# A change to a kernel

A Trainium2 kernel in Tile. Each change is traced through the code before it is run; then its result is given, and at the end why.

## The inputs

From the reference program:

~~~python
D_MODEL = 1024
BATCH = 1
SEQ = 256
DEPTH = 1
N_MIXERS = 4
RMS_EPS = 1e-6
N_MOD = 6
SB_HEADS = 16
SB_HEAD_DIM = D_MODEL // SB_HEADS
SB_QBLOCK = 128
GLA_HEADS = 4
GLA_DK = D_MODEL // (2 * GLA_HEADS)
GLA_DV = D_MODEL // GLA_HEADS
GLA_GATE_RANK = 16
GLA_GATE_TAU = 16.0
GLA_CHUNK = 64
GLA_IN = 2 * GLA_HEADS * GLA_DK + 2 * GLA_HEADS * GLA_DV + GLA_GATE_RANK
CONV_WIDTH = 3
DIL_PATTERNS = ((128, 1), (512, 4), (2048, 16))
DIL_GROUPS = len(DIL_PATTERNS)
DIL_HEADS = 8
DIL_HEAD_DIM = 64
DIL_QBLOCK = 128
MOE_GROUPS = 4
MOE_PER_GROUP = 8
MOE_EXPERTS = MOE_GROUPS * MOE_PER_GROUP
MOE_TOPK = 2
MOE_D_FF = D_MODEL // 2
MOE_BLOCK = 128
N_SB = (DEPTH + 3) // N_MIXERS
N_GLA = (DEPTH + 2) // N_MIXERS
N_CONV = (DEPTH + 1) // N_MIXERS
N_DIL = DEPTH // N_MIXERS
DEPTH_2 = 2
HEAD_DIM = 64
Q_BLOCK = 128
NEG_INF = -1e30
A_HEADS = 8
A_LATENT = 256
IDX_HEADS = 8
IDX_DIM = 64
TOPK_MAX = 256
B_HEADS = 4
C_HEADS = 16
REL_BUCKETS = 32
REL_MAX_DIST = 128
PEER_HEADS = 8
def setup_inputs(seed=0):
    out = dict(first_inputs(seed))
    for name, value in second_inputs(seed + 1).items():
        if name != "x":
            out[name + "_2"] = value
    return out
def setup_inputs(seed=0):
    import zlib
    import numpy as np
    out = dict(_drawn_inputs(seed))
    spreads = {}
    factors = {'ada_b': 3.432,
     'norm_g': 3.775,
     'moe_b_grp': 8.0,
     'moe_b_exp': 8.0,
     'norm_mix_2': 5.2,
     'norm_ffn_2': 4.685,
     'norm_final_2': 2.81,
     'a_kv_norm_2': 8.0,
     'b_subln_2': 8.0}
    for name, (base, spread) in spreads.items():
        noise = np.random.default_rng([zlib.crc32(name.encode()), seed]).standard_normal(out[name].shape)
        drawn = base * np.exp(spread * noise) if base else spread * noise
        out[name] = __import__('jax').numpy.asarray(drawn.astype(out[name].dtype))
    for name, factor in factors.items():
        out[name] = (out[name] * factor).astype(out[name].dtype)
    return out
~~~

## The kernel

This version passes the check below. Parts that the changes do not touch are left out, as marked.

~~~python
from contextlib import ExitStack
import numpy as np
import concourse.bass as bass
import concourse.bacc as bacc
import concourse.tile as tile
from concourse import mybir
F32 = mybir.dt.float32
F32R = mybir.dt.float32r
BF16 = mybir.dt.bfloat16
U32 = mybir.dt.uint32
I32 = mybir.dt.int32
AF = mybir.ActivationFunctionType
ALU = mybir.AluOpType
AX = mybir.AxisListType
PSUM = bass.MemoryType.PSUM
DRAM = bass.MemoryType.DRAM
P = 128
T = 256
D = 1024
NC = 8
EPS = 1e-6
NEG = -1e30
LOW = -3e38
SLOT = 2048
SB_H = 16
NE = 32
FF = 512
CAP = 64
EC = 4
EV_QI, EV_KI, EV_CKV, EV_QA, EV_QB, EV_KB, EV_VB = 0, 512, 640, 904, 1416, 1928, 2440
NT = 128
N_SPILL = 64
CONST = ["anti", "ge", "cum", "m_sb", "m_c"]
SMALL = [("ident", P), ("iota", P), ("one", P), ("strict", P), ("c1", 8), ("c2", 8), ("ng0", 8), ("ng1", 8), ("nm0", 8), ("nm1", 8),
         ("nf0", 8), ("nf1", 8), ("moe_br", 36), ("bf", 16), ("ab1", 48), ("ab2", 48), ("ab3", 48)]
SMALL_N = sum(w for _, w in SMALL)
class Ctx:
    pass
def const_arrays():
# ... lines 40 to 61 left out
    bucket = np.where(delta >= 0, bucket, 32)
    buckets = (np.arange(33)[:, None] == bucket[None, :]).astype(np.float32)
    return fixed, {"k_consts": consts, "k_buckets": buckets}
def setup(tc, ctx, aps):
    k = Ctx()
    k.tc, k.nc, k.a = tc, tc.nc, aps
    nc = tc.nc
    k.n, k.flip, k.lo = 0, False, ("dve", "pool", "dve", "pool")
    k.set, k.load, k.users = None, None, []
    k.bg, k.bgn = [], 0
    k.const = ctx.enter_context(tc.tile_pool(name="const", bufs=1))
    k.small = ctx.enter_context(tc.tile_pool(name="small", bufs=4))
    k.dram = ctx.enter_context(tc.tile_pool(name="dram", bufs=1, space=DRAM))
    k.xd = k.dram.tile([P, 2, D], F32, name="x_dram")
    k.gd = [k.dram.tile([P, D], F32, name=f"gate_dram{l}") for l in range(2)]
    k.g1d = k.dram.tile([P, D], F32, name="g1_dram")
    k.hh = k.const.tile([P, NC, T], F32R, name="hh")
    k.hl = k.const.tile([P, NC, T], F32R, name="hl")
    sm = k.const.tile([P, SMALL_N], F32, name="smalls")
    nc.sync.dma_start(sm, aps["k_small"])
    off = 0
    for n, w in SMALL:
        setattr(k, n, sm[:, off:off + w])
        off += w
    return k
def load_consts(k, pool):
    kc = tmp(k, pool, [P, len(CONST) * P], "kc", bufs=1)
    k.nc.sync.dma_start(kc, k.a["k_consts"])
    for i, n in enumerate(CONST):
        setattr(k, n, kc[:, i * P:(i + 1) * P])
def banks(k, name, **tags):
    k.tags = tags
    return k.tc.tile_pool(name="ps" + name, bufs=1, space=PSUM)
def bank(k, tag="w"):
    k.n += 1
    return k.pp.tile([P, 512], F32, name=f"{tag}{k.n}", tag=tag, bufs=k.tags[tag])
def wtile(k, shape, name, pool=None):
    k.n += 1
    n = int(np.prod(shape))
    t = (pool or k.ws).tile([P, k.slot], F32, name=f"{name}{k.n}", tag="ws")
    v = t[:, :n]
    if len(shape) == 2:
        v = v.rearrange("p (a b) -> p a b", a=shape[0])
    return v
def tmp(k, pool, shape, name, dt=F32, tag=None, bufs=None):
    k.n += 1
    return pool.tile(shape, dt, name=f"{name}{k.n}", tag=tag or name, bufs=bufs)
def split(k, pool, src, name, lo_eng="dve", bufs=2):
    nc = k.nc
    shape = list(src.shape)
    hi = tmp(k, pool, shape, name + "h", F32R, bufs=bufs)
    lo = tmp(k, pool, shape, name + "l", F32R, bufs=bufs)
    nc.scalar.copy(hi, src)
    if lo_eng == "dve":
        nc.vector.tensor_tensor(lo, src, hi, ALU.subtract)
    else:
        nc.gpsimd.tensor_tensor(lo, src, hi, ALU.subtract)
    return hi, lo
def load_split(k, w, c0, n, name):
    t = wtile(k, (NC, n), name)
    k.nc.sync.dma_start(t, w[:, c0:c0 + n].rearrange("(c p) n -> p c n", p=P))
    advance(k, k.bgn)
    out = []
    for q in range(4):
        hi, lo = split(k, k.wsp, t[:, 2 * q:2 * q + 2, :], "wsp", k.lo[q], bufs=4)
        out += [(hi[:, c, :], lo[:, c, :]) for c in range(2)]
    return out
def mm3(k, out, lhs, rhs, st):
    mm = k.nc.tensor.matmul
    mm(out, lhs[0], rhs[0], start=st, stop=True, skip_group_check=True)
    mm(out, lhs[0], rhs[1], start=False, stop=True, skip_group_check=True)
    mm(out, lhs[1], rhs[0], start=False, stop=True, skip_group_check=True)
SETS = {AF.Exp: "natural_log_exp_and_others", AF.Ln: "natural_log_exp_and_others", AF.Silu: "silu_and_others"}
def after(k, ins, prev):
    k.tc.add_manual_dep(ins.ins, prev.ins.name,
                        mybir.DependencyInfo(mybir.DependencyClass.NoSync, mybir.DependencyReason.DATA),
                        reason="table set order")
def act(k, out, in_, func, exact=False, **kw):
    want = "natural_log" if exact else SETS[func]
    if k.set != want:
        ld = k.nc.scalar.preload_act_table_set(want)
        for p in k.users:
            after(k, ld, p)
        k.set, k.load, k.users = want, ld, []
    ins = k.nc.scalar.activation(out, in_, func, **kw)
    after(k, ins, k.load)
    k.users.append(ins)
    return ins
def silu_cond(k, pool, c_cols, n, name):
    ca = pool.tile([P, NC, n], F32, name=name)
    k.nc.vector.memset(ca, 0.0)
    act(k, ca[:, :, 0], c_cols, AF.Silu)
    return ca
def ada_vec(k, l, v, rows=None, pe=False, part=4, get=None):
    nc = k.nc
    cond, w, bias, mod = k.cond[l], k.a[f"ada{l}"], k.ab[l], k.mod[l]
    for n in range(2):
        n0 = v * D + n * 512
        bcol = bias[:, v * NC + 4 * n:v * NC + 4 * n + 4]
        acc = tmp(k, k.aw, [P, 512], "adaacc", bufs=1)
        ps = bank(k, "a") if pe else None
        for kc in range(NC):
            if kc % part == 0:
                if kc:
                    yield
                wt = get() if get else wtile(k, (part, 512), "ada")
                nc.sync.dma_start(wt, w[kc * P:(kc + part) * P, n0:n0 + 512].rearrange("(c p) n -> p c n", p=P))
            c = kc % part
            if pe:
# ... lines 171 to 178 left out
        ps = bank(k)
# ... lines 180 to 194 left out
def advance(k, n=None):
    while k.bg and (n is None or n > 0):
        if next(k.bg[0], 0) == 0:
            k.bg.pop(0)
        elif n is not None:
            n -= 1
# ... lines 201 to 215 left out
def row_rstd(k, x, scratch):
    nc = k.nc
    ss = tmp(k, k.small, [P, 2], "rss")
    for th in range(2):
        k.users.append(nc.scalar.activation(scratch[:, th, :], x[:, th, :], AF.Square, accum_out=ss[:, th:th + 1]))
    return rstd_of(k, ss, D, [P, 2], "rrow")
def norm_T(k, g, sc, sh, pre=None):
    nc = k.nc
    gs = tmp(k, k.small, [P, NC], "ngs")
    nc.vector.scalar_tensor_tensor(gs, sc, 1.0, g, op0=ALU.add, op1=ALU.mult)
    xs = tmp(k, k.nw, [P, 2, D], "xs", bufs=1)
    r = row_rstd(k, k.x, xs)
    if pre is not None:
        gb = tmp(k, k.nw, [P, D], "gb", bufs=1)
        nc.sync.dma_start(gb, pre.partition_broadcast(P))
        ss = tmp(k, k.small, [P, 2], "rsg")
        for th in range(2):
            nc.vector.tensor_mul(k.x[:, th, :], k.x[:, th, :], gb)
            k.users.append(nc.scalar.activation(xs[:, th, :], k.x[:, th, :], AF.Square, accum_out=ss[:, th:th + 1]))
        nc.vector.tensor_mul(ss, ss, r)
        nc.vector.tensor_mul(ss, ss, r)
        r1, r = r, rstd_of(k, ss, D, [P, 2], "rrow2")
        nc.vector.tensor_mul(r, r, r1)
    for th in range(2):
        nc.vector.tensor_scalar_mul(xs[:, th, :], k.x[:, th, :], r[:, th:th + 1])
    if pre is not None:
        for th in range(2):
            nc.scalar.activation(k.x[:, th, :], k.x[:, th, :], AF.Copy, scale=r1[:, th:th + 1])
    for dp in range(4):
        ps = bank(k)
        for j in range(2):
            for th in range(2):
                nc.tensor.transpose(ps[:, j * T + th * P:j * T + th * P + P],
                                    xs[:, th, (2 * dp + j) * P:(2 * dp + j + 1) * P], k.ident)
        for j in range(2):
            dc = 2 * dp + j
            h = tmp(k, k.nw, [P, T], "hT", bufs=3)
            nc.scalar.activation(h, ps[:, j * T:(j + 1) * T], AF.Identity, bias=sh[:, dc:dc + 1], scale=gs[:, dc:dc + 1])
            nc.vector.tensor_copy(k.hh[:, dc, :], h)
            nc.vector.tensor_tensor(k.hl[:, dc, :], h, k.hh[:, dc, :], ALU.subtract)
    return gs, xs
def proj_psum(k, w, c0, n=256):
    parts = load_split(k, w, c0, n, "wT")
    ps = bank(k)
    for kc in range(NC):
        hi, lo = parts[kc]
        for i in range(n // P):
            cs = slice(i * P, (i + 1) * P)
            mm3(k, ps[:, i * T:(i + 1) * T], (hi[:, cs], lo[:, cs]), (k.hh[:, kc, :], k.hl[:, kc, :]), kc == 0 and i == 0)
    return ps[:, :n // P * T]
def proj_T(k, w, c0, n, dst, scale=1.0):
    src = proj_psum(k, w, c0, n).rearrange("p (m t) -> p m t", t=T)
    k.nc.scalar.activation(dst, src, AF.Copy, scale=scale)
def proj_rows(k, w, c0, n, dst):
    nc = k.nc
    parts = load_split(k, w, c0, n, "wR")
    ps = bank(k)
    for kc in range(NC):
        for th in range(2):
            ts = slice(th * P, (th + 1) * P)
            mm3(k, ps[:, th * 256:th * 256 + n], (k.hh[:, kc, ts], k.hl[:, kc, ts]), parts[kc], kc == 0 and th == 0)
    nc.scalar.copy(dst, ps.rearrange("p (h n) -> p h n", h=2)[:, :, :n])
def few_psum(k, pool, w, c0, n):
    nc = k.nc
    parts = load_split(k, w, c0, n, "wF")
    pt = bank(k)
    for kc in range(NC):
        mm3(k, pt[:n, :T], parts[kc], (k.hh[:, kc, :], k.hl[:, kc, :]), kc == 0)
    rT = tmp(k, pool, [n, T], f"few{n}", bufs=1)
    nc.scalar.copy(rT, pt[:n, :T])
    ps = bank(k)
    for th in range(2):
        nc.tensor.transpose(ps[:, th * n:(th + 1) * n], rT[:, th * P:(th + 1) * P], k.ident[:n, :n])
    return ps[:, :2 * n]
def out_proj(k, oT, w, gate):
    nc = k.nc
    for q in range(4):
        parts = load_split(k, w, q * 256, 256, "wO")
        ps = bank(k)
# ... lines 295 to 303 left out
def evac_split(k, pair, i, src):
    k.nc.scalar.copy(pair[0][:, i, :], src)
    k.nc.vector.tensor_tensor(pair[1][:, i, :], src, pair[0][:, i, :], ALU.subtract)
def acc_to_x(k, acc, gate, pool):
    nc = k.nc
    for th in range(2):
        for n in range(2):
            y = tmp(k, pool, [P, 512], "ya", bufs=2)
            nc.vector.tensor_mul(y, acc[th][n], gate[:, n * 512:(n + 1) * 512])
            nc.vector.tensor_add(k.x[:, th, n * 512:(n + 1) * 512], k.x[:, th, n * 512:(n + 1) * 512], y)
def final_norm(k, gvec, dst):
    nc = k.nc
    r = row_rstd(k, k.x, tmp(k, k.nw, [P, 2, D], "xs", bufs=1))
    gb = tmp(k, k.nw, [P, D], "gb", bufs=1)
    nc.sync.dma_start(gb, gvec.partition_broadcast(P))
    for th in range(2):
        nc.vector.scalar_tensor_tensor(dst[:, th, :], k.x[:, th, :], r[:, th:th + 1], gb, op0=ALU.mult, op1=ALU.mult)
def masks(k, pool):
    for n in ("ident", "m_sb", "m_c"):
        t = tmp(k, pool, [P, P], n + "_b", BF16, bufs=1)
        k.nc.vector.tensor_copy(t, getattr(k, n))
        setattr(k, n + "_b", t)
def sb_attention(k, gate, between):
    nc, a = k.nc, k.a
    w = a["sb_w_in"]
    with k.tc.tile_pool(name="sb", bufs=2) as pool:
        qT = pool.tile([P, 8, T], F32, name="sb_qT", tag="sb_q", bufs=1)
        kT = pool.tile([P, 8, T], F32, name="sb_kT", tag="sb_k", bufs=1)
        v = pool.tile([P, 2, D], F32, name="sb_v", bufs=1)
        e = pool.tile([P, SB_H, 384], F32, name="sb_e", bufs=1)
        zs = pool.tile([P, SB_H, 384], F32, name="sb_z", bufs=1)
        mm = lambda o, l, r, st, **kw: nc.tensor.matmul(o, l, r, start=st, stop=True, skip_group_check=True, **kw)
        for g in range(4):
            proj_T(k, w, g * 256, 256, qT[:, 2 * g:2 * g + 2, :], scale=0.125)
            proj_T(k, w, D + g * 256, 256, kT[:, 2 * g:2 * g + 2, :])
            for h in range(4 * g, 4 * g + 4):
                pr, b = h // 2, 64 * (h % 2)
                z = bank(k, "s")
                mm(z[:, :T], kT[b:b + 64, pr, :P], qT[b:b + 64, pr, :], True)
                mm(z[:, T:T + P], kT[b:b + 64, pr, P:], qT[b:b + 64, pr, P:], False)
                mm(z[:, :P], k.ident_b, k.m_sb_b, False)
                mm(z[:, T:T + P], k.ident_b, k.m_sb_b, False)
                nc.vector.tensor_scalar_min(e[:, h, :], z[:, :384], 40.0)
                nc.scalar.copy(zs[:, h, :], z[:, :384])
            act(k, e[:, 4 * g:4 * g + 4, :], e[:, 4 * g:4 * g + 4, :], AF.Exp)
        for g in range(8):
            act(k, e[:, 2 * g:2 * g + 2, :], e[:, 2 * g:2 * g + 2, :], AF.Ln, exact=True, bias=1.0)
        oT = [pool.tile([P, 8, T], F32R, name=f"sb_oT{i}", tag=t, bufs=1) for i, t in enumerate(("sb_q", "sb_k"))]
        for g in range(4):
            proj_rows(k, w, 2 * D + g * 256, 256, v[:, :, g * 256:(g + 1) * 256])
            for pr in range(2 * g, 2 * g + 2):
                po = bank(k, "o")
                for j in range(2):
                    h, b = 2 * pr + j, 64 * j
                    sp = e[:, h, :]
                    nc.vector.tensor_tensor(sp, zs[:, h, :], sp, ALU.max)
                    c = bank(k, "s")
                    mm(c[:, :T], k.ge, sp[:, :T], True)
                    mm(c[:, P:T], k.one, sp[:, T:], False)
                    mm(c[:, T:T + P], k.ge, sp[:, T:], False)
                    nc.vector.tensor_tensor(zs[:, h, :], zs[:, h, :], c[:, :384], ALU.subtract)
                    at = sp
                    act(k, at, zs[:, h, :], AF.Exp)
                    vh = slice(h * 64, (h + 1) * 64)
                    mm(po[b:b + 64, :T], v[:, 0, vh], at[:, :T], True, tile_position=(0, b))
                    mm(po[b:b + 64, P:T], v[:, 1, vh], at[:, T:], False, tile_position=(0, b))
                evac_split(k, oT, pr, po[:, :T])
        between()
        out_proj(k, oT, a["sb_w_out"], gate)
def moe_route(k, pool):
    nc, a = k.nc, k.a
    ps = few_psum(k, pool, a["moe_wr"], 0, 36)
    one = lambda shape, name, dt=F32: tmp(k, pool, shape, name, dt, bufs=1)
# ... lines 377 to 382 left out
    for th in range(2):
# ... lines 384 to 401 left out
    for th in range(2):
# ... lines 403 to 425 left out
    M = one([P, 2, NE], "moeM")
# ... lines 427 to 430 left out
    pr = bank(k)
    mm = lambda o, l, r, st: nc.tensor.matmul(o, l, r, start=st, stop=True, skip_group_check=True)
# ... lines 433 to 444 left out
def moe_round(k, pool, Wd, rk, gs, sh, xs, gate):
    nc, a = k.nc, k.a
    acc = [[bank(k, "o") for n in range(2)] for th in range(2)]
    for ch in range(NE // EC):
        S = tmp(k, pool, [P, 2, EC, CAP], "moeS", F32R)
        Sw = tmp(k, pool, [P, 2, EC, CAP], "moeSw")
        es = slice(ch * EC, (ch + 1) * EC)
        for th in range(2):
# ... lines 453 to 464 left out
        for pr in range(EC // 2):
            e0 = ch * EC + pr * 2
            ws = {}
            for nm in ("g", "u"):
                for j in range(2):
                    for hf in range(2):
                        t = wtile(k, (4, FF), "moe" + nm)
                        nc.sync.dma_start(t, a["moe_" + nm][e0 + j, hf * 512:(hf + 1) * 512, :].rearrange(
                            "(c p) f -> p c f", p=P))
                        ws[nm, j, hf] = t
            for j in range(2):
                for hf in range(2):
                    t = wtile(k, (2, D), "moed", k.ws2)
                    nc.sync.dma_start(t, a["moe_d"][e0 + j, hf * 256:(hf + 1) * 256, :].rearrange(
                        "(c p) f -> p c f", p=P))
                    ws["d", j, hf] = t
            pgu = {}
            for nm in ("g", "u"):
                pgu[nm] = bank(k)
                for kc in range(NC):
                    for j in range(2):
                        c0 = pr * P + j * CAP
                        nc.tensor.matmul(pgu[nm][j * CAP:(j + 1) * CAP, :], hg[:, kc, c0:c0 + CAP],
                                         ws[nm, j, kc // 4][:, kc % 4, :], start=kc == 0, stop=kc == NC - 1,
                                         skip_group_check=True, tile_position=(0, j * CAP))
            sg = tmp(k, pool, [P, FF], "moesg")
# ... lines 491 to 498 left out
            for th in range(2):
                nc.tensor.transpose(pw[:, th * P:(th + 1) * P],
                                    Sw[:, th].rearrange("p e c -> p (e c)")[:, pr * P:(pr + 1) * P], k.ident)
            SwT = tmp(k, pool, [P, 2, P], "moeSwT")
            nc.scalar.copy(SwT.rearrange("p h t -> p (h t)"), pw[:, :T])
            od = tmp(k, pool, [P, 2, 512], "moeod")
            for n in range(2):
                po = bank(k)
                for kc in range(4):
                    for j in range(2):
                        nc.tensor.matmul(po[j * CAP:(j + 1) * CAP, :], aT[:, kc, j * CAP:(j + 1) * CAP],
                                         ws["d", j, kc // 2][:, kc % 2, n * 512:(n + 1) * 512],
                                         start=kc == 0, stop=kc == 3, skip_group_check=True,
                                         tile_position=(0, j * CAP))
                if n == 0:
                    nc.vector.tensor_copy(od[:, n, :], po)
                else:
                    nc.scalar.copy(od[:, n, :], po)
            first, last = ch == 0 and pr == 0, ch == NE // EC - 1 and pr == EC // 2 - 1
            for th in range(2):
                for n in range(2):
                    nc.tensor.matmul(acc[th][n], SwT[:, th, :], od[:, n, :], start=first, stop=last)
    acc_to_x(k, acc, gate, pool)
def moe(k, gs, sh, xs_f, gate, ahead):
    nc = k.nc
    with k.tc.tile_pool(name="moe", bufs=2) as pool:
        M, Wd, rk, cnt = moe_route(k, pool)
        xs = split(k, pool, xs_f, "moexs", bufs=1)
        cm = tmp(k, pool, [P, 1], "moecm", bufs=1)
        nc.vector.tensor_reduce(cm, cnt, AX.X, ALU.max)
        over = tmp(k, pool, [P, 3], "moeover", bufs=1)
        for r in range(3):
            nc.vector.tensor_scalar(over[:, r:r + 1], cm, float(CAP * (r + 1)), None, op0=ALU.is_gt)
        rounds = tmp(k, pool, [P, 1], "moerounds", bufs=1)
        nc.vector.tensor_reduce(rounds, over, AX.X, ALU.add)
        ri = tmp(k, pool, [P, 1], "moeri", I32, bufs=1)
        nc.vector.tensor_copy(ri, rounds)
        moe_round(k, pool, Wd, rk, gs, sh, xs, gate)
        ahead()
        nr = nc.values_load(ri[0:1, 0:1], min_val=0, max_val=3)
        with k.tc.For_i(0, nr, 1):
            nc.vector.tensor_scalar_add(rk, rk, -float(CAP))
            moe_round(k, pool, Wd, rk, gs, sh, xs, gate)
    k.set, k.users = None, []
WIN = (slice(T, T + P), slice(0, T))
def scores(k, q, kk, bias=None, mask=None):
    mm = lambda o, l, r, st: k.nc.tensor.matmul(o, l, r, start=st, stop=True, skip_group_check=True)
    ps = bank(k, "s")
    mm(ps[:, :T], q[:, P:], kk, True)
    mm(ps[:, T:T + P], q[:, :P], kk[:, :P], False)
    if bias is not None:
        mm(ps[:, :T], k.ident, bias, False)
        mm(ps[:, T:T + P], k.ident, bias[:, P:], False)
    if mask is not None:
        mm(ps[:, P:T], k.ident_b, mask, False)
        mm(ps[:, T:T + P], k.ident_b, mask, False)
    return ps
def exps(k, e, src):
    nc = k.nc
    m, z, zi = (tmp(k, k.small, [P, 2], n) for n in ("smm", "smz", "smi"))
    for th in range(2):
        nc.vector.tensor_reduce(m[:, th:th + 1], src[:, WIN[th]], AX.X, ALU.max, negate=True)
    for th in range(2):
        act(k, e[:, WIN[th]], src[:, WIN[th]], AF.Exp, bias=m[:, th:th + 1], accum_out=z[:, th:th + 1])
    nc.vector.reciprocal(zi, z)
    return zi
def transpose_probs(k, pool, e, name):
    nc = k.nc
    pt = bank(k, "t")
    nc.tensor.transpose(pt[:, :P], e[:, T:T + P], k.ident)
    nc.tensor.transpose(pt[:, P:2 * P], e[:, :P], k.ident)
    nc.tensor.transpose(pt[:, 2 * P:3 * P], e[:, P:T], k.ident)
    pT = tmp(k, pool, [P, 384], name)
    nc.scalar.copy(pT, pt[:, :384])
    return pT
def pipelined(n, first, second):
    prev = None
    for h in range(n + 1):
        cur = first(h) if h < n else None
        if h:
            second(h - 1, prev)
        prev = cur
def even_mixer(k, gate, between):
    nc, a = k.nc, k.a
    w = a["ev_in"]
    mm = lambda o, l, r, st, **kw: nc.tensor.matmul(o, l, r, start=st, stop=True, skip_group_check=True, **kw)
    with k.tc.tile_pool(name="ev", bufs=2) as pool:
        one = lambda shape, name, dt=F32: tmp(k, pool, shape, name, dt, bufs=1)
        lv = one([P, 4, 64], "lv")
        nc.sync.dma_start(lv.rearrange("p a b -> p (a b)"), a["lam"].partition_broadcast(P))
        lp = one([P, 2, 64], "lp")
        nc.vector.tensor_mul(lp, lv[:, 0::2, :], lv[:, 1::2, :])
# ... lines 591 to 596 left out
        for g in range(2):
            proj_T(k, w, EV_QI + g * 256, 256, qi[:, 2 * g:2 * g + 2, :], scale=0.125)
        ki = one([P, 1, T], "ki")
        proj_T(k, w, EV_KI, P, ki)
        rb = one([33, 12], "rb")
        nc.vector.memset(rb, NEG)
        nc.sync.dma_start(rb[:32, :], a["rel_bias"])
        bk = tmp(k, pool, [33, 512], "bk", tag="osq", bufs=1)
        nc.sync.dma_start(bk, a["k_buckets"])
        pu = bank(k)
        mm(pu[:12, :], rb, bk, True)
        us = one([12, 512], "us")
        nc.vector.tensor_copy(us, pu[:12, :])
        ud = k.dram.tile([12, 512], F32, name="u_dram")
        nc.sync.dma_start(ud, us)
        wi = one([P, 2, 8], "wi")
        nc.vector.tensor_scalar_mul(wi.rearrange("p h n -> p (h n)"), few_psum(k, pool, w, EV_CKV + 256, 8), 8.0 ** -0.5)
        ckv = one([P, 2, 256], "ckv")
        proj_rows(k, w, EV_CKV, 256, ckv)
        isc = one([P, 2, T], "isc")
        for th in range(2):
            n = P * (th + 1)
            for h in range(8):
# ... lines 620 to 624 left out
                if h == 0:
                    nc.vector.tensor_scalar_mul(isc[:, th, :n], r[:, :n], wi[:, th, h:h + 1])
                else:
                    nc.vector.scalar_tensor_tensor(isc[:, th, :n], r[:, :n], wi[:, th, h:h + 1], isc[:, th, :n],
                                                   op0=ALU.mult, op1=ALU.add)
            nc.vector.tensor_add(isc[:, th, th * P:n], isc[:, th, th * P:n], k.m_c)
        mb = one([P, 384], "mb")
        for th in range(2):
            n = P * (th + 1)
            cur = isc[:, th, :n]
            for r in range(8):
                m8 = tmp(k, k.small, [P, 8], "m8")
                nc.vector.max(m8, cur)
                nxt = tmp(k, pool, [P, T], "selw", bufs=2)[:, :n]
                nc.vector.match_replace(nxt, m8, cur, LOW)
                cur = nxt
            nc.vector.tensor_scalar(mb[:, WIN[th]], cur, -2e38, NEG, op0=ALU.is_gt, op1=ALU.mult)
        H = one([P, 12, T], "hank")
        for g in range(2):
            hk = wtile(k, (6, T), "hk")
            nc.sync.dma_start(hk, bass.AP(ud.tensor, ud.offset + 6 * g * 512, [[1, P], [512, 6], [1, T]]))
            for i in range(3):
                ps = bank(k)
                mm(ps, k.anti, hk[:, 2 * i:2 * i + 2, :], True)
                j = 6 * g + 2 * i
                nc.scalar.copy(H[:, j:j + 2, :], ps.rearrange("p (h t) -> p h t", h=2))
        qb, kb = one([P, 4, T], "qb"), one([P, 4, T], "kb")
        vb = one([P, 2, 512], "vb")
        for g in range(2):
            gs = slice(2 * g, 2 * g + 2)
            proj_T(k, w, EV_QB + g * 256, 256, qb[:, gs, :], scale=0.125)
            proj_T(k, w, EV_KB + g * 256, 256, kb[:, gs, :])
            proj_rows(k, w, EV_VB + g * 256, 256, vb[:, :, g * 256:(g + 1) * 256])
        kvn = one([P, 256], "kvn")
        nc.sync.dma_start(kvn, a["kvn"].partition_broadcast(P))
        ss = one([P, 2], "kvss")
        for th in range(2):
            junk = tmp(k, pool, [P, 256], "kvj", bufs=1)
            nc.scalar.activation(junk, ckv[:, th, :], AF.Square, accum_out=ss[:, th:th + 1])
        r = rstd_of(k, ss, 256, [P, 2], "kvr")
        kvT = one([P, 2, T], "kvT")
        pk = bank(k)
        for th in range(2):
            nc.vector.scalar_tensor_tensor(ckv[:, th, :], ckv[:, th, :], r[:, th:th + 1], kvn, op0=ALU.mult, op1=ALU.mult)
            for c in range(2):
                nc.tensor.transpose(pk[:, c * T + th * P:c * T + th * P + P], ckv[:, th, c * P:(c + 1) * P], k.ident)
        nc.scalar.copy(kvT.rearrange("p c s -> p (c s)"), pk)
        between()
        oT = [one([P, 8, T], f"ev_oT{i}", F32R) for i in range(2)]
        ob = [bank(k, "o") for th in range(2)]
        def diff_probs(h):
            es, bias = [], H[:, 8 + h, :]
            for j in range(2):
                qj, kj = qb[64 * j:64 * j + 64, h, :], kb[64 * j:64 * j + 64, h, :]
                e = tmp(k, pool, [P, 384], "ebd", bufs=4)
                if j == 0:
                    ps = scores(k, qj, kj, bias)
                    zi = exps(k, e, ps)
                else:
                    ps = scores(k, qj, kj)
                    nc.vector.tensor_tensor(e[:, :T], ps[:, :T], bias, ALU.add)
                    nc.vector.tensor_tensor(e[:, T:], ps[:, T:384], bias[:, P:], ALU.add)
                    zi = exps(k, e, e)
                    nc.vector.tensor_scalar_mul(zi, zi, nlam)
                es.append((e, zi))
            (e0, z0), (e1, z1) = es
            for th in range(2):
                nc.vector.tensor_scalar_mul(e1[:, WIN[th]], e1[:, WIN[th]], z1[:, th:th + 1])
                nc.vector.scalar_tensor_tensor(e0[:, WIN[th]], e0[:, WIN[th]], z0[:, th:th + 1], e1[:, WIN[th]],
                                               op0=ALU.mult, op1=ALU.add)
            return e0
        def diff_out(h, e):
            pT = transpose_probs(k, pool, e, "pTb")
            cs = slice(h * P, (h + 1) * P)
            mm(ob[0][:, cs], pT[:, :P], vb[:, 0, cs], h == 0)
            mm(ob[1][:, cs], pT[:, P:T], vb[:, 0, cs], h == 0)
            mm(ob[1][:, cs], pT[:, T:], vb[:, 1, cs], False)
        pipelined(4, diff_probs, diff_out)
        qa = one([P, 4, T], "qa")
        for g in range(2):
            proj_T(k, w, EV_QA + g * 256, 256, qa[:, 2 * g:2 * g + 2, :], scale=0.125)
        ukv = one([P, 2, 2, 512], "ukv")
        for i, n in enumerate(("w_uk", "w_uv")):
            nc.sync.dma_start(ukv[:, i], a[n].rearrange("(c p) n -> p c n", p=P))
        ka, va = one([P, 4, T], "ka"), one([P, 2, 512], "va")
        for g in range(2):
            ps = bank(k)
            for i in range(2):
                pr = 2 * g + i
                for c in range(2):
                    mm(ps[:, i * T:(i + 1) * T], ukv[:, 0, c, pr * P:(pr + 1) * P], kvT[:, c, :], i == 0 and c == 0)
            nc.scalar.copy(ka[:, 2 * g:2 * g + 2, :], ps.rearrange("p (m t) -> p m t", m=2))
        for th in range(2):
            ps = bank(k)
            for c in range(2):
                mm(ps, kvT[:, c, th * P:(th + 1) * P], ukv[:, 1, c, :], c == 0)
            nc.scalar.copy(va[:, th, :], ps)
        sub = one([P, P], "subln")
        nc.sync.dma_start(sub, a["subln"].partition_broadcast(P))
        oss = one([P, 2, 4], "oss")
        orow = one([P, 2, 4, P], "orow")
        for th in range(2):
            nc.scalar.copy(orow[:, th].rearrange("p h e -> p (h e)"), ob[th])
            sq = tmp(k, pool, [P, 4, P], "osq", bufs=1)
            nc.scalar.activation(sq, orow[:, th], AF.Square)
            nc.vector.tensor_reduce(oss[:, th, :], sq, AX.X, ALU.add)
        r = rstd_of(k, oss, P, [P, 2, 4], "obr")
        nc.vector.tensor_scalar_mul(r, r, 1.0 - (0.8 - 0.6))
        for th in range(2):
# ... lines 734 to 736 left out
        def diff_T(g):
            pt = bank(k)
            for j in range(2):
                for th in range(2):
                    nc.tensor.transpose(pt[:, j * T + th * P:j * T + th * P + P], orow[:, th, 2 * g + j, :], k.ident)
            for j in range(2):
                evac_split(k, oT, 4 + 2 * g + j, pt[:, j * T:(j + 1) * T])
        def sel_probs(h):
            bm = tmp(k, pool, [P, 384], "bm")
            nc.gpsimd.tensor_tensor(bm[:, :T], mb[:, :T], H[:, h, :], ALU.add)
            nc.gpsimd.tensor_tensor(bm[:, T:], mb[:, T:], H[:, h, P:], ALU.add)
            b = 64 * (h % 2)
            ps = scores(k, qa[b:b + 64, h // 2, :], ka[b:b + 64, h // 2, :])
            e = tmp(k, pool, [P, 384], "ebd", bufs=4)
            nc.vector.tensor_tensor(e, ps[:, :384], bm, ALU.add)
            zi = exps(k, e, e)
            for th in range(2):
                nc.vector.tensor_scalar_mul(e[:, WIN[th]], e[:, WIN[th]], zi[:, th:th + 1])
            return e
        po = [None]
        def sel_out(h, e):
            pT = transpose_probs(k, pool, e, "pTb")
            b = 64 * (h % 2)
            if b == 0:
                po[0] = bank(k, "o")
            vh = slice(h * 64, (h + 1) * 64)
            mm(po[0][b:b + 64, :T], va[:, 0, vh], pT[:, :T], True, tile_position=(0, b))
            mm(po[0][b:b + 64, P:T], va[:, 1, vh], pT[:, T:], False, tile_position=(0, b))
            if b:
                evac_split(k, oT, h // 2, po[0][:, :T])
            if h in (3, 5):
                diff_T((h - 3) // 2)
# ... lines 769 to 771 left out
def odd_mixer(k, gate, between):
    nc, a = k.nc, k.a
    w = a["od_in"]
    mm = lambda o, l, r, st, **kw: nc.tensor.matmul(o, l, r, start=st, stop=True, skip_group_check=True, **kw)
    with k.tc.tile_pool(name="od", bufs=2) as pool:
        one = lambda shape, name, dt=F32: tmp(k, pool, shape, name, dt, bufs=1)
# ... lines 778 to 783 left out
        ps = few_psum(k, pool, w, 3 * D, 16).rearrange("p (h n) -> p h n", h=2)
# ... lines 785 to 800 left out
        for th in range(2):
# ... lines 802 to 818 left out
            def probs(i):
                h = 4 * g + i
                ps = scores(k, qT[:, h, :], kT[:, h, :], mask=k.m_c_b)
                e = tmp(k, pool, [P, 384], "ebd", bufs=4)
                zi = exps(k, e, ps)
                for th in range(2):
                    nc.vector.tensor_scalar_mul(e[:, WIN[th]], e[:, WIN[th]], zi[:, th:th + 1])
                return e
            def out(i, e):
                h, b = 4 * g + i, 64 * (i % 2)
                pT = transpose_probs(k, pool, e, "pTb")
                if b == 0:
                    po[0] = bank(k, "o")
                vh = slice(h * 64, (h + 1) * 64)
                mm(po[0][b:b + 64, :T], v[:, 0, vh], pT[:, :T], True, tile_position=(0, b))
                mm(po[0][b:b + 64, P:T], v[:, 1, vh], pT[:, T:], False, tile_position=(0, b))
                if b:
                    evac_split(k, oT, h // 2, po[0][:, :T])
# ... lines 837 to 839 left out
def peer_route(k, l, idx):
    nc, a = k.nc, k.a
    with ExitStack() as st:
        pool = st.enter_context(k.tc.tile_pool(name=f"route{l}", bufs=1))
        k.ws, k.slot = st.enter_context(k.tc.tile_pool(name=f"rws{l}", bufs=3)), 2048
        k.wsp = st.enter_context(k.tc.tile_pool(name=f"rwsp{l}", bufs=2))
        one = lambda shape, name, dt=F32: tmp(k, pool, shape, name, dt, bufs=1)
# ... lines 847 to 859 left out
        for th in range(2):
# ... lines 861 to 905 left out
        for th in range(2):
# ... lines 907 to 910 left out
def peer(k, l):
    nc, a = k.nc, k.a
    spill = k.dram.tile([N_SPILL, P, T], F32, name=f"peer_a{l}")
# ... lines 914 to 916 left out
    with k.tc.tile_pool(name=f"peer{l}", bufs=2) as pool, k.tc.tile_pool(name=f"pws{l}", bufs=4) as wp:
# ... lines 918 to 920 left out
        k.bg = [ada_vec(k, l + 1, 5, k.gd[l], part=2, get=get)]
        if l == 0:
            k.bg += [ada_vec(k, 2, v, part=2, get=get) for v in (1, 0, 4, 3)] + [ada_vec(k, 2, 2, k.g1d, part=2, get=get)]
        def stream(src):
            k.n += 1
            t = wp.tile([P, D], F32, name=f"pst{k.n}", tag="pst")
            if src is not None:
                nc.sync.dma_start(t, src)
            return t
        def act_tile(i):
            ps = bank(k, "u")
            u = stream(a[f"pu{l}"][i]).rearrange("p (c e) -> p c e", c=NC)
            for hf in range(2):
                uh, ul = split(k, pool, u[:, hf * 4:(hf + 1) * 4, :], "pu", lo_eng="pool", bufs=3)
                for c in range(4):
                    dc = hf * 4 + c
                    mm3(k, ps[:, :T], (uh[:, c, :], ul[:, c, :]), (k.hh[:, dc, :], k.hl[:, dc, :]), dc == 0)
            A = tmp(k, pool, [P, T], "peerA", bufs=3)
            nc.scalar.activation(A, ps[:, :T], AF.Gelu_apprx_tanh)
            return A
        peer_route(k, l, idx)
        with k.tc.tile_pool(name=f"peerg{l}", bufs=1) as gpool:
            G = gpool.tile([P, NT, T], F32, name=f"G{l}")
# ... lines 944 to 957 left out
            def get(i):
                if i >= N_SPILL:
                    return act_tile(i)
                A = tmp(k, pool, [P, T], "peerA", bufs=3)
                nc.sync.dma_start(A, spill[i])
                return A
            order = list(range(N_SPILL, NT)) + list(range(N_SPILL))
            nxt = get(order[0])
            for m, i in enumerate(order):
                advance(k, 1)
                A = nxt
                if m + 1 < NT:
                    nxt = get(order[m + 1])
                nc.vector.tensor_mul(A, A, G[:, i, :])
                wh, wl = split(k, pool, A, "pw", bufs=3)
                v = stream(a[f"pv{l}"][i])
                for n in range(2):
                    vs = split(k, pool, v[:, n * 512:(n + 1) * 512], "pv", bufs=3)
                    for th in range(2):
                        ts = slice(th * P, (th + 1) * P)
                        mm3(k, acc[th][n], (wh[:, ts], wl[:, ts]), vs, m == 0)
    k.x = k.xst.enter_context(k.tc.tile_pool(name=f"x{l + 1}", bufs=1)).tile([P, 2, D], F32, name=f"x_res{l + 1}")
    with k.tc.tile_pool(name=f"pend{l}", bufs=2) as pool:
        gate = tmp(k, pool, [P, D], "pgate", bufs=1)
        nc.sync.dma_start(k.x, k.xd)
        nc.sync.dma_start(gate, k.gd[l])
        acc_to_x(k, acc, gate, pool)
    outer.close()
    k.set, k.users = None, []
class Section:
    def __init__(self, k, name, slots, **tags):
        self.k, self.name, self.slots, self.tags = k, name, slots, tags
    def __enter__(self):
        k, self.st = self.k, ExitStack()
        open_ = lambda n, b: self.st.enter_context(k.tc.tile_pool(name=self.name + n, bufs=b))
        k.pp = self.st.enter_context(banks(k, self.name, **self.tags))
        k.work, k.wsp, k.aw = open_("work", 2), open_("wsp", 2), open_("aw", 2)
        if self.slots:
            k.ws, k.slot = open_("ws", self.slots), SLOT
        return k
    def __exit__(self, *e):
        return self.st.__exit__(*e)
def program(k, out):
    nc, a, tc = k.nc, k.a, k.tc
    norm = lambda n: tc.tile_pool(name="nw" + n, bufs=2)
    k.ab = (k.ab1, k.ab2, k.ab3)
    k.mod = [k.const.tile([P, 48], F32, name=f"mod{i}") for i in range(3)]
    k.xst = ExitStack()
    k.x = k.xst.enter_context(tc.tile_pool(name="x0", bufs=1)).tile([P, 2, D], F32, name="x_res")
    nc.sync.dma_start(k.x, a["x"].rearrange("(h p) d -> p h d", p=P))
    with tc.tile_pool(name="wsa", bufs=6) as k.ws, tc.tile_pool(name="gatea", bufs=1) as gp:
        k.slot = SLOT
        cond2 = silu_cond(k, k.const, k.c2, 1, "cond2")
        k.cond = (silu_cond(k, gp, k.c1, 32, "cond1"), cond2, cond2)
        g2 = gp.tile([P, D], F32, name="g2a")
        with Section(k, "a", 0, w=2, s=3, o=2, a=1):
            g1 = tmp(k, k.work, [P, D], "g1", bufs=1)
            load_consts(k, k.work)
            masks(k, k.work)
            k.bg = [ada_vec(k, 0, 1, pe=True), ada_vec(k, 0, 0, pe=True)]
            advance(k)
            with norm("a") as k.nw:
                norm_T(k, k.ng0, k.mod[0][:, 8:16], k.mod[0][:, 0:8])
            k.bg = [ada_vec(k, 0, 2, g1), ada_vec(k, 0, 4), ada_vec(k, 0, 3), ada_vec(k, 0, 5, g2),
                    ada_vec(k, 1, 1), ada_vec(k, 1, 0)]
            k.bgn = 2
            sb_attention(k, g1, lambda: advance(k))
            k.bgn = 0
        with Section(k, "e", 0, w=4, o=4), tc.tile_pool(name="ws2", bufs=4) as k.ws2, norm("e") as k.nw:
            gs, xs = norm_T(k, k.ng1, k.mod[0][:, 32:40], k.mod[0][:, 24:32])
            moe(k, gs, k.mod[0][:, 24:32], xs, g2, lambda: None)
    for l in range(2):
        mod = k.mod[l + 1]
        with Section(k, f"m{l}", 5, w=2, s=3, t=1, o=2):
            g1 = tmp(k, k.work, [P, D], "g1", bufs=1)
            load_consts(k, k.work)
            masks(k, k.work)
            with norm(f"m{l}") as k.nw:
                norm_T(k, (k.nm0, k.nm1)[l], mod[:, 8:16], mod[:, 0:8], a["final_g"] if l == 0 else None)
            if l == 0:
                k.bg = [ada_vec(k, 1, 2, g1), ada_vec(k, 1, 4), ada_vec(k, 1, 3)]
                k.bgn = 1
            else:
                nc.sync.dma_start(g1, k.g1d)
            (even_mixer, odd_mixer)[l](k, g1, lambda: None)
            advance(k)
            k.bgn = 0
            nc.sync.dma_start(k.xd, k.x)
            with norm(f"f{l}") as k.nw:
                norm_T(k, (k.nf0, k.nf1)[l], mod[:, 32:40], mod[:, 24:32])
        k.xst.close()
        peer(k, l)
    with norm("end") as k.nw:
        o = tmp(k, k.nw, [P, 2, D], "fin", bufs=1)
        final_norm(k, a["norm_final"], o)
        nc.sync.dma_start(out.rearrange("(h p) d -> p h d", p=P), o)
    k.xst.close()
def host_inputs(i):
    f = {n: np.asarray(v) for n, v in i.items()}
    ev = f["even_w_in_2"][0]
    qa, ckv, qi, ki, wi, qb, kb, vb = np.split(ev, np.cumsum([512, 256, 512, 64, 8, 512, 512])[:7], axis=1)
    cols = lambda v: v.reshape(-1, P).T
    a = {
        "x": f["x"][0],
# ... lines 1062 to 1068 left out
        "norm_final": f["norm_final_2"],
        "ev_in": np.concatenate([qi, ki, ki, ckv, wi, qa, qb, kb, vb], axis=1),
        "ev_out": f["even_w_out_2"][0], "kvn": f["a_kv_norm_2"][0],
        "w_uk": f["a_w_uk_2"][0].reshape(256, 512),
# ... lines 1073 to 1076 left out
    for l in range(2):
        a[f"pq{l}"] = f["peer_w_q_2"][l]
        a[f"pk{l}"] = f["peer_sub_keys_2"][l].transpose(2, 0, 1).reshape(P, 2 * P)
        a[f"pu{l}"] = f["peer_u_2"][l].reshape(NT, P, NC, P).transpose(0, 3, 2, 1).reshape(NT, P, NC * P)
        a[f"pv{l}"] = f["peer_v_2"][l].reshape(NT, P, D)
    fixed, consts = const_arrays()
    a.update(consts)
    rows = lambda v: np.broadcast_to(v, (P, v.shape[-1]))
    small = dict(fixed, c1=cols(f["c"][0]), c2=cols(f["c_2"][0]),
                 ng0=cols(f["norm_g"][0, 0]), ng1=cols(f["norm_g"][0, 1]),
                 nm0=cols(f["norm_mix_2"][0]), nm1=cols(f["norm_mix_2"][1]),
                 nf0=cols(f["norm_ffn_2"][0]), nf1=cols(f["norm_ffn_2"][1]),
# ... lines 1089 to 1091 left out
    a["k_small"] = np.concatenate([small[n] for n, _ in SMALL], axis=1)
    return {n: np.ascontiguousarray(v) for n, v in a.items()}
def kernel(**inputs):
    from concourse.bass_utils import run_bass_kernel_spmd
    nc = bacc.Bacc("TRN2", target_bir_lowering=False, num_devices=1)
    arrays = host_inputs(inputs)
    aps = {n: nc.dram_tensor("in_" + n, v.shape, mybir.dt.from_np(v.dtype), kind="ExternalInput").ap()
           for n, v in arrays.items()}
    out = nc.dram_tensor("out_0", (T, D), F32, kind="ExternalOutput").ap()
    with tile.TileContext(nc) as tc, ExitStack() as ctx:
        k = setup(tc, ctx, aps)
        program(k, out)
    r = run_bass_kernel_spmd(nc, [{"in_" + n: v for n, v in arrays.items()}], core_ids=[0])
    return np.asarray(r.results[0]["out_0"]).reshape(1, T, D)
~~~

## The check

Each version is built for the chip and then run in the instruction-level simulator with its race detector on. The run must end, and the outputs must be finite and agree with the reference within bounds. A version can fail by a data race, a semaphore race, a deadlock, NaN or inf, wrong values, a read of memory that it has not written, or a refusal by the build. The simulator fills memory that was never written with NaN and refuses most reads of bytes that still belong to an earlier tile. Tile gives a tile its slot at its first write; tiles of one tag take their slots in the order in which the code first writes them, while other ready work may be reordered; a deadlock over slots is found when the kernel is built.

## Change 1, to the kernel above

~~~diff
--- before.py
+++ after.py
@@ -68,7 +68,7 @@
     nc = tc.nc
     k.n, k.flip, k.lo = 0, False, ("dve", "pool", "dve", "pool")
     k.set, k.load, k.users = None, None, []
-    k.bg, k.bgn = [], 0
+    k.bg, k.bgn, k.ahead = [], 0, []
     k.const = ctx.enter_context(tc.tile_pool(name="const", bufs=1))
     k.small = ctx.enter_context(tc.tile_pool(name="small", bufs=4))
     k.dram = ctx.enter_context(tc.tile_pool(name="dram", bufs=1, space=DRAM))
@@ -117,9 +117,12 @@
     else:
         nc.gpsimd.tensor_tensor(lo, src, hi, ALU.subtract)
     return hi, lo
+def load(k, w, c0, n, name, pool=None):
+    t = wtile(k, (NC, n), name, pool)
+    k.nc.sync.dma_start(t, w[:, c0:c0 + n].rearrange("(c p) n -> p c n", p=P))
+    return t
 def load_split(k, w, c0, n, name):
-    t = wtile(k, (NC, n), name)
-    k.nc.sync.dma_start(t, w[:, c0:c0 + n].rearrange("(c p) n -> p c n", p=P))
+    t = k.ahead.pop(0) if k.ahead else load(k, w, c0, n, name)
     advance(k, k.bgn)
     out = []
     for q in range(4):
@@ -519,11 +522,10 @@
                 for n in range(2):
                     nc.tensor.matmul(acc[th][n], SwT[:, th, :], od[:, n, :], start=first, stop=last)
     acc_to_x(k, acc, gate, pool)
-def moe(k, gs, sh, xs_f, gate, ahead):
+def moe(k, gs, sh, xs, gate, ahead):
     nc = k.nc
     with k.tc.tile_pool(name="moe", bufs=2) as pool:
         M, Wd, rk, cnt = moe_route(k, pool)
-        xs = split(k, pool, xs_f, "moexs", bufs=1)
         cm = tmp(k, pool, [P, 1], "moecm", bufs=1)
         nc.vector.tensor_reduce(cm, cnt, AX.X, ALU.max)
         over = tmp(k, pool, [P, 3], "moeover", bufs=1)
@@ -605,7 +607,7 @@
         nc.sync.dma_start(bk, a["k_buckets"])
         pu = bank(k)
         mm(pu[:12, :], rb, bk, True)
-        us = one([12, 512], "us")
+        us = tmp(k, pool, [12, 512], "us", tag="osq", bufs=1)
         nc.vector.tensor_copy(us, pu[:12, :])
         ud = k.dram.tile([12, 512], F32, name="u_dram")
         nc.sync.dma_start(ud, us)
@@ -641,7 +643,7 @@
             nc.vector.tensor_scalar(mb[:, WIN[th]], cur, -2e38, NEG, op0=ALU.is_gt, op1=ALU.mult)
         H = one([P, 12, T], "hank")
         for g in range(2):
-            hk = wtile(k, (6, T), "hk")
+            hk = wtile(k, (6, T), "hk", k.pre)
             nc.sync.dma_start(hk, bass.AP(ud.tensor, ud.offset + 6 * g * 512, [[1, P], [512, 6], [1, T]]))
             for i in range(3):
                 ps = bank(k)
@@ -703,21 +705,21 @@
         qa = one([P, 4, T], "qa")
         for g in range(2):
             proj_T(k, w, EV_QA + g * 256, 256, qa[:, 2 * g:2 * g + 2, :], scale=0.125)
-        ukv = one([P, 2, 2, 512], "ukv")
+        ukv = wtile(k, (4, 512), "ukv", k.pre)
         for i, n in enumerate(("w_uk", "w_uv")):
-            nc.sync.dma_start(ukv[:, i], a[n].rearrange("(c p) n -> p c n", p=P))
+            nc.sync.dma_start(ukv[:, 2 * i:2 * i + 2], a[n].rearrange("(c p) n -> p c n", p=P))
         ka, va = one([P, 4, T], "ka"), one([P, 2, 512], "va")
         for g in range(2):
             ps = bank(k)
             for i in range(2):
                 pr = 2 * g + i
                 for c in range(2):
-                    mm(ps[:, i * T:(i + 1) * T], ukv[:, 0, c, pr * P:(pr + 1) * P], kvT[:, c, :], i == 0 and c == 0)
+                    mm(ps[:, i * T:(i + 1) * T], ukv[:, c, pr * P:(pr + 1) * P], kvT[:, c, :], i == 0 and c == 0)
             nc.scalar.copy(ka[:, 2 * g:2 * g + 2, :], ps.rearrange("p (m t) -> p m t", m=2))
         for th in range(2):
             ps = bank(k)
             for c in range(2):
-                mm(ps, kvT[:, c, th * P:(th + 1) * P], ukv[:, 1, c, :], c == 0)
+                mm(ps, kvT[:, c, th * P:(th + 1) * P], ukv[:, 2 + c, :], c == 0)
             nc.scalar.copy(va[:, th, :], ps)
         sub = one([P, P], "subln")
         nc.sync.dma_start(sub, a["subln"].partition_broadcast(P))
@@ -1005,8 +1007,9 @@
     k.xst = ExitStack()
     k.x = k.xst.enter_context(tc.tile_pool(name="x0", bufs=1)).tile([P, 2, D], F32, name="x_res")
     nc.sync.dma_start(k.x, a["x"].rearrange("(h p) d -> p h d", p=P))
+    ws = ExitStack()
+    k.pre, k.slot = ws.enter_context(tc.tile_pool(name="wpre", bufs=3)), SLOT
     with tc.tile_pool(name="wsa", bufs=6) as k.ws, tc.tile_pool(name="gatea", bufs=1) as gp:
-        k.slot = SLOT
         cond2 = silu_cond(k, k.const, k.c2, 1, "cond2")
         k.cond = (silu_cond(k, gp, k.c1, 32, "cond1"), cond2, cond2)
         g2 = gp.tile([P, D], F32, name="g2a")
@@ -1023,12 +1026,17 @@
             k.bgn = 2
             sb_attention(k, g1, lambda: advance(k))
             k.bgn = 0
-        with Section(k, "e", 0, w=4, o=4), tc.tile_pool(name="ws2", bufs=4) as k.ws2, norm("e") as k.nw:
-            gs, xs = norm_T(k, k.ng1, k.mod[0][:, 32:40], k.mod[0][:, 24:32])
-            moe(k, gs, k.mod[0][:, 24:32], xs, g2, lambda: None)
+        with Section(k, "e", 0, w=4, o=4), tc.tile_pool(name="ws2", bufs=4) as k.ws2, tc.tile_pool(name="mx", bufs=1) as mx:
+            def ahead():
+                k.ahead = [load(k, a["ev_in"], EV_QI + g * 256, 256, "wT", k.pre) for g in range(2)]
+                k.ahead.append(load(k, a["ev_in"], EV_KI, P, "wT", k.pre))
+            with norm("e") as k.nw:
+                gs, xs = norm_T(k, k.ng1, k.mod[0][:, 32:40], k.mod[0][:, 24:32])
+                xs = split(k, mx, xs, "moexs", bufs=1)
+            moe(k, gs, k.mod[0][:, 24:32], xs, g2, ahead)
     for l in range(2):
         mod = k.mod[l + 1]
-        with Section(k, f"m{l}", 5, w=2, s=3, t=1, o=2):
+        with Section(k, f"m{l}", (4, 6)[l], w=2, s=3, t=1, o=2):
             g1 = tmp(k, k.work, [P, D], "g1", bufs=1)
             load_consts(k, k.work)
             masks(k, k.work)
@@ -1045,6 +1053,7 @@
             nc.sync.dma_start(k.xd, k.x)
             with norm(f"f{l}") as k.nw:
                 norm_T(k, (k.nf0, k.nf1)[l], mod[:, 32:40], mod[:, 24:32])
+        ws.close()
         k.xst.close()
         peer(k, l)
     with norm("end") as k.nw:
~~~

### Trace

1. The diff, in order.
   - `setup`: new list `k.ahead`.
   - `load` is factored out of `load_split`. `load_split` now takes `k.ahead.pop(0)` when the list is not empty.
   - `moe`: takes an already split pair `xs`, and its own `split` line goes.
   - `even_mixer`: `us` moves to tag "osq". `hk` moves to pool `k.pre`. `ukv` becomes a `wtile` of (4, 512) in `k.pre`, with flattened indices.
   - `program`: pool "wpre" (3 slots of 8192 B) opens after "x0" and `k.slot` is set there. Section "e" gains pool "mx", an `ahead` function and a shorter "nwe" pool. Sections "m0"/"m1" get 4/6 slots instead of 5. `ws.close()` comes before `k.xst.close()`.

2. `k.ahead`: does each popped tile hold what its caller expects? `ahead()` appends QI columns 0..255 (8x256 = 2048 elements), QI 256..511 (2048), then KI (8x128 = 1024). It runs after the first `moe_round`. The `few_psum` in `moe_route` calls `load_split` earlier, while the list is empty. The printed lines of `moe_round` use `wtile` only. `norm_T` in m0 has no load. In `even_mixer`, `proj_T(k, w, EV_QI + g * 256, 256, ...)` for g = 0 and 1 pops the first two, and `proj_T(k, w, EV_KI, P, ki)` pops the third. Widths 256, 256, 128 match. The next call, `few_psum(..., EV_CKV + 256, 8)`, finds an empty list and loads. Lines 591-596 lie between but precede the QI use; their content is not shown.

3. Binding: does `load` use a live pool? With `pool=None`, `wtile` takes `k.ws`, which is "wsa" in sections a and e, the section's "ws" in m0 and m1, and "rws" in `peer_route`. `k.slot` is SLOT = 2048 before the first `wtile`. `k.pre` is bound before `ahead` can run. All names resolve.

4. Slots of "wpre", tag "ws", 3 slots. First writes in order: wT0, wT1, wTki, hk0, hk1, ukv.
   - hk0 needs wT0's release. Its readers are the four `split` calls in the first `proj_T`, and their operands wait on nothing in this pool.
   - hk1 needs wT1 and ukv needs wTki, both read before the `ckv` work.
   - No reader of an early tile depends on a later tile of this pool, so no slot cycle forms.
   - hk is (6, 256) = 1536 elements and ukv 4x512 = 2048, both within the slot.

5. Prefetch across `For_i`: the three DMAs are issued before `values_load` and consumed after the loop. Could another access touch those bytes? "wpre" stays open over the whole loop and the body writes "wsa", "ws2" and "moe" tiles only, as far as printed. With nr = 0 the tiles are simply still there. The readers are scalar copies and vector/gpsimd subtracts, which wait on the DMA's completion through Tile. Is semaphore handling at the back edge endangered by a DMA in flight? The back edge begins with a drain and all-engine barriers, and Tile generates every semaphore involved. The code adds none by hand.

6. `xs` in "mx": `norm_T` returns the tile from "nwe", and `split(k, mx, xs, "moexs", bufs=1)` reads it inside the `with norm("e")` block. After the block closes, the "moe" pool may occupy those bytes, and its first writers must wait for the scalar copy and vector subtract, an ordinary release dependency. The pair is two [P, 2, 1024] F32R tiles, as before. In the printed part of `moe`, `xs_f` was used by the removed line alone, and `moe_round` already received the pair. Does anything in `moe` still allocate from the closed `k.nw`? The printed lines use `pool`, `k.ws`, `k.ws2`, `k.wsp` and banks; the left-out parts of `moe_route` and `moe_round` cannot be checked.

7. `us` on tag "osq" with bufs=1: `bk` is the prior tile. `us` is first written by `nc.vector.tensor_copy(us, pu[:12, :])`, which needs `pu`, produced by the matmul reading `bk`. That matmul is `bk`'s last reader, so the release precedes the write with no cycle. Next is `sq` in the `orow` loop, which waits for the DMA `ud <- us`. That DMA waits on nothing later. Sizes: 512 fp32 = 2048 B for all three. The matmul writes `pu[:12, :]` fully, so no unwritten row is copied.

8. `hk` reads `ud` through a hand-built access pattern. Offset 6*g*512, steps [1, 128], [512, 6], [1, 256]: the maximum within one head is 127 + 255 = 382 < 512, and g = 1 ends inside 12 rows. The source is DRAM, so the partition-step rule for SBUF does not bite. Does the write of `ud` still order before the read? The Trainium skill says two DMAs through one queue are not ordered, so a semaphore wait is needed. The DRAM dependency on `ud` is carried by tile tracking; only the destination pool changed.

9. `ukv` indices: the old [i, c] becomes 2*i + c. `w_uk` (256 x 512, so c = 0..1) lands in 0:2 and `w_uv` in 2:4. Readers are `ukv[:, c, pr * P:...]` and `ukv[:, 2 + c, :]`. These agree, and every element is written.

10. Section m0 with 4 slots: does any path hold more? `load_split` holds one tile while `advance(k, 1)` lets an ada step load one `(4, 512)` tile that the step appears to consume. Two are live at most by that reading; the consuming lines of `ada_vec` are partly left out.

11. Pool nesting: x0, wpre, wsa, gatea, section a, then section e with ws2, mx, nwe (closed), moe. Later m0 closes, `ws.close()` frees wpre, then `k.xst.close()` frees x0. This is last-in first-out. At l = 1 the second `ws.close()` does nothing.

12. Space, limit about 208 KiB (224 less 16 of scratch). Common: hh + hl 16384, smalls 3088, mod 576, cond2 32, and roughly 1536 for "small" gives about 21616.
    - Section a: 21616 + x 8192 + wpre 24576 + wsa 49152 + cond1 and g2 5120 + g1, kc, masks 7424 + wsp 16384 + adaacc 2048 + sb 73728 = 208240. About 4,600 B remain for temporaries in `out_proj` and `ada_vec`, whose lines are left out.
    - Section m0: 21616 + 8192 + 24576 + 7424 + 16384 + 2048 + 32768 = 113008. The visible "ev" tiles come to about 91.8 KB, giving some 205 KB, so a few KB remain. With 5 slots there would be about none.
    - Section e: 160112 before the "moe" pool. Its tiles, with `aT` taken from its use, are about 31744 plus hg at 8192 or 16384, so roughly 4 KB to 12 KB remain for unseen ones.
    
    No printed line breaks the limit, but the total cannot be closed.

13. Forecast. No ordering, index, shape or lifetime fault follows from the printed lines. The riskiest new access is the prefetched `wT` tiles read after the loop. It closes because "wpre" outlives the loop and the three pops match the three loads in order and width. The residual risk is a build refusal for space in section a or e, where the margin rests on left-out tiles; a closed `k.nw` used in unseen lines is less likely. The version is expected to pass.

Verdict before the run: it passes the check (chance of passing: 75 in 100).

### Result

The version passed the check.

## Why change 1 passed

A near version deadlocked:

~~~text
DeadlockException: Deadlock detected!
Tile moeg825_4250 (needed by I-4178, BassTileLoopBlock from kernel.py::542) is waiting for a slot of tag 'ws' of pool 'wsa' (bufs=6); only 3 of that tag's slots are held (by wT807_4158, wT808_4160, wT809_4162), but this control-flow block can't start until as many are free as its body uses.
If the tiles on a line above must be live at the same time, raise bufs= for their tag or give some of them another tag.
  line 1109, in kernel: with tile.TileContext(nc) as tc, ExitStack() as ctx:
~~~

From that version to this one (the hunks that bear on the fault; 4 others are left out):

~~~diff
--- before.py
+++ after.py
@@ -118,6 +118,6 @@
         nc.gpsimd.tensor_tensor(lo, src, hi, ALU.subtract)
     return hi, lo
-def load(k, w, c0, n, name):
-    t = wtile(k, (NC, n), name)
+def load(k, w, c0, n, name, pool=None):
+    t = wtile(k, (NC, n), name, pool)
     k.nc.sync.dma_start(t, w[:, c0:c0 + n].rearrange("(c p) n -> p c n", p=P))
     return t
@@ -1010,6 +1009,6 @@
     nc.sync.dma_start(k.x, a["x"].rearrange("(h p) d -> p h d", p=P))
     ws = ExitStack()
-    k.ws, k.slot = ws.enter_context(tc.tile_pool(name="wsa", bufs=6)), SLOT
-    with tc.tile_pool(name="gatea", bufs=1) as gp:
+    k.pre, k.slot = ws.enter_context(tc.tile_pool(name="wpre", bufs=3)), SLOT
+    with tc.tile_pool(name="wsa", bufs=6) as k.ws, tc.tile_pool(name="gatea", bufs=1) as gp:
         cond2 = silu_cond(k, k.const, k.c2, 1, "cond2")
         k.cond = (silu_cond(k, gp, k.c1, 32, "cond1"), cond2, cond2)
@@ -1028,13 +1027,15 @@
             sb_attention(k, g1, lambda: advance(k))
             k.bgn = 0
-        with Section(k, "e", 0, w=4, o=4), tc.tile_pool(name="ws2", bufs=4) as k.ws2, norm("e") as k.nw:
+        with Section(k, "e", 0, w=4, o=4), tc.tile_pool(name="ws2", bufs=4) as k.ws2, tc.tile_pool(name="mx", bufs=1) as mx:
             def ahead():
-                k.ahead = [load(k, a["ev_in"], EV_QI + g * 256, 256, "wT") for g in range(2)]
-                k.ahead.append(load(k, a["ev_in"], EV_KI, P, "wT"))
-            gs, xs = norm_T(k, k.ng1, k.mod[0][:, 32:40], k.mod[0][:, 24:32])
+                k.ahead = [load(k, a["ev_in"], EV_QI + g * 256, 256, "wT", k.pre) for g in range(2)]
+                k.ahead.append(load(k, a["ev_in"], EV_KI, P, "wT", k.pre))
+            with norm("e") as k.nw:
+                gs, xs = norm_T(k, k.ng1, k.mod[0][:, 32:40], k.mod[0][:, 24:32])
+                xs = split(k, mx, xs, "moexs", bufs=1)
             moe(k, gs, k.mod[0][:, 24:32], xs, g2, ahead)
     for l in range(2):
         mod = k.mod[l + 1]
-        with Section(k, f"m{l}", (0, 6)[l], w=2, s=3, t=1, o=2):
+        with Section(k, f"m{l}", (4, 6)[l], w=2, s=3, t=1, o=2):
             g1 = tmp(k, k.work, [P, D], "g1", bufs=1)
             load_consts(k, k.work)
~~~

The change could most easily have broken where `ahead()` issues loads that stay live across `with k.tc.For_i(0, nr, 1):`. The three tiles are written before the loop and read only by the `proj_T` calls in `even_mixer`, after it.

The lines that keep this right are `k.pre, k.slot = ws.enter_context(tc.tile_pool(name="wpre", bufs=3)), SLOT` and the `k.pre` argument to `load`. The loop body's `wtile(k, (4, FF), "moe" + nm)` takes slots of "wsa", where nothing is now held across the loop.

In the near version the same loads used "wsa", and the message names them as the holders: `wT807_4158`, `wT808_4160`, `wT809_4162`. One expert pair writes eight `moeg`/`moeu` tiles, so the body likely needs all 6 slots. By the message's rule the block cannot start until as many slots are free as its body uses; three were held for readers behind the loop. Tile found that cycle while building, so that version produced no program for a chip.

Within "wpre" the later `hk` and `ukv` tiles each wait for a `wT` tile whose readers come earlier in the code and do not depend on them, so no new cycle forms there.

The trace in hindsight. The forecast was right. Step 5 decided it: it put the risk at the loads held over `For_i` and noted that the body writes "wsa", "ws2" and "moe" tiles only. It tested bytes and semaphores, and did not state that a loop block needs its body's slots free before it starts; the near version's message supplies that rule.

Step 5's list of what the loop body writes is too short: `moe_round` ends in `acc_to_x`, which writes `k.x` in pool "x0", and its matmuls write PSUM banks. None of these lies in "wpre", so the step's conclusion stands. Step 10 counts one tile per ada step, but the only printed `yield` of `ada_vec` comes before a load at `kc` above 0; unless a left-out line yields too, one step runs from the second half of `n` = 0 into `n` = 1 and loads two tiles, one after the other. The sums recount: 208240 B in section a leaves about 4,600 B; 113008 B in m0 plus about 91800 B of "ev" tiles leaves about 8,000 B.

The space totals of step 12 rested on left-out tiles (`hg`, `aT`, those of `out_proj`), as did the unseen uses of `k.nw` in step 6 and of `ada_vec` in step 10. The pass settles those for the build and simulator.

To carry over. When loads are hoisted ahead of a Tile loop and read after it, count the slots they hold per pool and tag against what the loop body takes from the same tag: by the message, the loop cannot start until as many slots are free as its body uses.
